# A change to a kernel

A Trainium2 kernel in raw Bass. Each change is traced through the code before it is run; then its result is given, and at the end why.

## The inputs

From the reference program:

~~~python
D_MODEL = 1024
BATCH = 1
SEQ = 512
DEPTH = 2
DEC_BATCH = 8
DEC_SEQ = 16
PAST_LEN = 256
CHUNK = 64
Q_BLOCK = 128
N_A = DEPTH // 2
N_B = DEPTH - N_A
SB_HEADS = 16
SB_HEAD_DIM = D_MODEL // SB_HEADS
SB_WIDTH = SB_HEADS * SB_HEAD_DIM
DA_HEADS = 8
DA_HEAD_DIM = D_MODEL // (2 * DA_HEADS)
DA_V_DIM = 2 * DA_HEAD_DIM
DA_WIDTH = DA_HEADS * DA_V_DIM
DA_QK_WIDTH = DA_HEADS * 2 * DA_HEAD_DIM
ROT_DIM = DA_HEAD_DIM // 4
ROPE_THETA = 500000.0
NORM_EPS = 1e-6
MASK_VALUE = -1e30
kernel_name = "yoco_stickbreak_diffattn_stream_step"
_drawn_inputs = setup_inputs
def setup_inputs(seed: int = 0) -> dict:
    key = jax.random.key(seed)
    ks = jax.random.split(key, 32)
    f32 = jnp.float32
    D = D_MODEL
    sd = D ** -0.5
    def nrm(k, shape, s=1.0):
        return jax.random.normal(k, shape, f32) * s
    def gain(k, shape):
        return 1.0 + 0.05 * jax.random.normal(k, shape, f32)
    return {
        "x_prompt": nrm(ks[0], (BATCH, SEQ, D)),
        "x_sample": nrm(ks[1], (DEC_BATCH, DEC_SEQ, D)),
        "c_prompt": nrm(ks[2], (BATCH, D)),
        "c_sample": nrm(ks[3], (DEC_BATCH, D)),
        "cache_a_k": nrm(ks[4], (N_A, DEC_BATCH, PAST_LEN, SB_HEADS, SB_HEAD_DIM)),
        "cache_a_v": nrm(ks[5], (N_A, DEC_BATCH, PAST_LEN, SB_HEADS, SB_HEAD_DIM)),
        "cache_b_k": nrm(ks[6], (DEC_BATCH, PAST_LEN, DA_HEADS, 2, DA_HEAD_DIM)),
        "cache_b_v": nrm(ks[7], (DEC_BATCH, PAST_LEN, DA_HEADS, DA_V_DIM)),
        "ln_pre_a": gain(ks[8], (N_A, D)),
        "ln_post_a": gain(ks[9], (N_A, D)),
        "mod_w_a": nrm(ks[10], (N_A, D, 3 * D), sd),
        "mod_b_a": nrm(ks[11], (N_A, 3 * D), 0.02),
        "w_in_a": nrm(ks[12], (N_A, D, 4 * SB_WIDTH), sd),
        "w_out_a": nrm(ks[13], (N_A, SB_WIDTH, D), SB_WIDTH ** -0.5),
        "ln_kv": gain(ks[14], (D,)),
        "mod_w_kv": nrm(ks[15], (D, 2 * D), sd),
        "mod_b_kv": nrm(ks[16], (2 * D,), 0.02),
        "w_kv_b": nrm(ks[17], (D, DA_QK_WIDTH + DA_WIDTH), sd),
        "ln_pre_b": gain(ks[18], (N_B, D)),
        "ln_post_b": gain(ks[19], (N_B, D)),
        "mod_w_b": nrm(ks[20], (N_B, D, 3 * D), sd),
        "mod_b_b": nrm(ks[21], (N_B, 3 * D), 0.02),
        "w_in_b": nrm(ks[22], (N_B, D, DA_QK_WIDTH + DA_WIDTH), sd),
        "w_out_b": nrm(ks[23], (N_B, DA_WIDTH, D), DA_WIDTH ** -0.5),
        "lambda_q1": nrm(ks[24], (N_B, DA_HEAD_DIM), 0.1),
        "lambda_k1": nrm(ks[25], (N_B, DA_HEAD_DIM), 0.1),
        "lambda_q2": nrm(ks[26], (N_B, DA_HEAD_DIM), 0.1),
        "lambda_k2": nrm(ks[27], (N_B, DA_HEAD_DIM), 0.1),
        "subln_b": gain(ks[28], (N_B, DA_V_DIM)),
    }
def setup_inputs(seed=0):
    import zlib
    import numpy as np
    out = dict(_drawn_inputs(seed))
    spreads = {}
    factors = {'mod_b_kv': 2.701, 'lambda_q1': 5.746, 'lambda_k1': 8.0}
    for name, (base, spread) in spreads.items():
        noise = np.random.default_rng([zlib.crc32(name.encode()), seed]).standard_normal(out[name].shape)
        drawn = base * np.exp(spread * noise) if base else spread * noise
        out[name] = __import__('jax').numpy.asarray(drawn.astype(out[name].dtype))
    for name, factor in factors.items():
        out[name] = (out[name] * factor).astype(out[name].dtype)
    return out
~~~

## The kernel

This version passes the check below. Parts that the changes do not touch are left out, as marked.

~~~python
import math
from contextlib import ExitStack
import numpy as np
import concourse.bass as bass
from concourse import mybir
from concourse.alu_op_type import AluOpType as ALU
F32 = mybir.dt.float32
BF16 = mybir.dt.bfloat16
F32R = mybir.dt.float32r
ACT = mybir.ActivationFunctionType
AX = mybir.AxisListType
P = 128
D = 1024
KT = D // P
SEQ = 512
NT = SEQ // P
NSEQ = 8
NEW = 16
TT = NT + 1
TOK = TT * P
PAST = 256
PK = PAST // P
KEYS = PAST + NEW
PAIRS = 8
HD = 64
NC = 512
# ... lines 27 to 33 left out
HEAD = 8
# ... lines 35 to 65 left out
def build(nc, i, o):
    ctx = ExitStack()
    with ctx:
        def sb(name, shape, dt=F32):
            return ctx.enter_context(nc.sbuf_tensor(name, shape, dt))
        def sem(name):
            return ctx.enter_context(nc.semaphore(name))
# ... lines 73 to 78 left out
        X, RA, RB, RC, RD, KN = (region(20) for _ in range(6))
        WR, RH = region(16), region(5)
# ... lines 81 to 84 left out
        def sub(r, a, n):
            return r[:, int(a * KB):int(a * KB) + n]
        def cut(r, a, /, **dims):
            names = " ".join(dims)
            return sub(r, a, math.prod(dims.values())).rearrange(f"p ({names}) -> p {names}", **dims)
# ... lines 90 to 95 left out
        G = [sb(f"gate_{l}", [P, 2, D]) for l in "ab"]
# ... lines 97 to 109 left out
        yvar = sb("yvar", [P, 3, TT])
# ... lines 111 to 116 left out
        gvec = [[sub(X, 8 * l + 4 * b, D) for b in range(2)] for l in range(2)]
        def msum(pos):
            return sub(RH, 3, NC) if pos % 2 == 0 else sub(RC, 16, NC) if pos < 4 else sub(X, 16, NC)
        xh, h32a = tok(KN), feat(RB)
        kT, qT, gT, v, knat, qnat = feat(RA), feat(RB), feat(RC), tok(RD), tok(KN), tok(RC)
        xh2, hkv32, hb32 = tok(RC), feat(RD), feat(RB)
        kbT, qbT, vb, kbn, qbn, obuf = feat(RA), feat(RB), tok(RD), tok(KN), tok(X), tok(X)
        ysb = tok(KN)
        junk = [sub(RH, 2 * b, NC) for b in range(2)]
        qz = cut(WR, 8, b=2, h=2, n=NC)
        AT = cut(KN, 0, h=2, j=NT, q=NC)
        vst = cut(KN, 16, b=2, j=NT, n=P)
        beta, stay, ex = cut(X, 0, b=4, n=NC), cut(X, 8, b=4, n=NC), cut(X, 16, b=2, n=NC)
        pr, wT = cut(KN, 0, b=2, c=2, n=NC), cut(KN, 8, b=2, n=NC)
        kc = [cut(KN, 8 * b, k=PK, n=D) for b in range(2)]
        vc = [cut(RD, 8 * b, k=PK, n=D) for b in range(2)]
        vnew = [sub(KN, 16, D), sub(RD, 16, D)]
        ktc = [cut(X, 8.5 * b, k=PAIRS, n=KEYS) for b in range(2)]
        qb = cut(X, 17, k=PAIRS, n=32)
# ... lines 136 to 142 stand in the diff
        swT = cut(KN, 18, k=3, n=WTW)
        gate0 = G[0][:, :, :].rearrange("p a n -> p (a n)")
        spr, cmat, osb = cut(gate0, 0, g=2, n=KEYS), cut(gate0, 3, g=2, n=P), cut(gate0, 4, b=2, n=2 * P)
        sq = cut(gate0, 0, b=2, n=D)
        ps = [ctx.enter_context(nc.psum_tensor(f"bank{b}", [P, NC], F32)) for b in range(8)]
        caches = {
# ... lines 149 to 151 left out
            "bv": i["cache_b_v"].rearrange("s (k p) h d -> s p k (h d)", p=P),
        }
        out_p = {
# ... lines 155 to 158 left out
            "bv": o["bv_p"].rearrange("b (t p) h d -> p (b t) (h d)", p=P),
# ... lines 160 to 168 left out
        bv_rows = o["bv_s"].rearrange("s q h d -> s q (h d)")
        o_scratch, x_scratch = i["o_scratch"], i["x_scratch"]
# ... lines 171 to 179 left out
        A0, YA, B0, YB = 0, 6, 8, 14
        dst_of = {"ak": knat, "av": v, "aq": qnat, "bk": kbn, "bv": vb, "bq": qbn}
        freed, count = {}, {"act": 0, "dve": 0}
        for ci, (kind, _, _) in enumerate(chunks):
# ... lines 184 to 198 left out
        s_const, s_mask, s_x, s_c, s_vec = sem("const_in"), sem("mask_in"), sem("x_in"), sem("c_in"), sem("vectors_in")
        s_maskb, s_silu_c, s_cz, s_lam, s_lamx, s_sub = (sem(n) for n in (
            "masks_cast", "silu_c", "c_zeroed", "lambda_dots", "lambda_exp", "subln_scaled"))
        s_gb, s_first = sem("gate_vectors_in"), [sem(f"first_in{n}") for n in range(4)]
        s_w, s_mw = [sem(f"weights_in{b}") for b in range(2)], [sem(f"mod_weights_in{b}") for b in range(2)]
        s_whi, s_wlo, s_wu = sem("w_high"), sem("w_low"), sem("w_slot_used")
        s_mu, s_macc, s_msum, s_mout, s_mdone = (sem(n) for n in (
            "mod_slot_used", "mod_first_summed", "mod_partial_read", "mod_out", "mod_read"))
        s_dve = sem("dve_chain")
        s_ss, s_var, s_sqrt, s_xh = sem("squares_summed"), sem("variance"), sem("sqrt_done"), sem("normed_ready")
        s_tr, s_trA, s_trV = sem("transposed"), sem("transposed_read_act"), sem("transposed_read_dve")
        s_pj, s_pjA, s_pjV = sem("projected"), sem("projected_read_act"), sem("projected_read_dve")
# ... lines 211 to 218 stand in the diff
        s_ghi, s_glo, s_g, s_gr = ([sem(f"g_{n}_{l}") for l in "ab"] for n in ("w_high", "w_low", "projected", "read"))
        a_qz, a_vst, a_z, a_sig, a_ex, a_mul, a_t, a_at, a_av, a_or = (sem("a_" + n) for n in (
            "q_staged", "v_staged", "z_ready", "sigmoids", "scanned", "a_ready", "t_ready", "at_ready", "o_ready", "o_read"))
        c_kt, c_krA, c_krV, c_q, c_z, c_sig, c_ex, c_mul, c_t, c_at, c_av, c_or = (sem("c_" + n) for n in (
            "k_transposed", "k_read_act", "k_read_dve", "q_staged", "z_ready", "sigmoids", "scanned",
            "a_ready", "t_ready", "at_ready", "o_ready", "o_read"))
        c_k, c_v, c_vn = ([sem(f"c_{n}_in{b}") for b in range(2)] for n in ("k", "v", "vnew"))
# ... lines 226 to 236 stand in the diff
            ci, s = divmod(n, SL)
            if s == SL - 1:
                eng.wait_ge(s_pj, TT * (ci + 1))
            else:
                eng.wait_ge(s_wu, (SL - 1) * ci + s + 1)
        def wait_read(eng, ci, t):
            for e, v_ in freed[ci, t]:
                eng.wait_ge({"act": s_pjA, "dve": s_pjV}[e], v_)
# ... lines 245 to 248 left out
        GROUPS = [("s", 0), ("s", 1)] + [("p", k) for k in range(KT)]
        tr_of, uses = {}, []
        for st in STAGES:
            tr_of[st] = []
            for g, (kind, k) in enumerate(GROUPS):
                affine = st in ("xa", "xb")
                engines = ["dve"] if (affine and kind == "s") or st == "og" else ["act", "dve"] if st == "xb" \
# ... lines 256 to 268 left out
        def tr_dst(dst, g):
            kind, k = GROUPS[g]
# ... lines 271 to 290 left out
        def _(sp):
            sp.dma_start(cin, i["cT"]).then_inc(s_c, 16)
            sp.dma_start(const[:, :], i["consts"]).then_inc(s_const, 16)
            sp.dma_start(first[0], i["mod_w_a"][0].rearrange("(k p) n -> p k n", p=P)[:, :, 0:NC]).then_inc(s_first[0], 16)
# ... lines 295 to 313 left out
            for l, (bias, ln) in enumerate(((i["mod_b_a"], i["ln_post_a"]), (i["mod_b_b"], i["ln_post_b"]))):
                sp.dma_start(gvec[l][0], bias[0, 2 * D:3 * D].partition_broadcast(P)).then_inc(s_gb, 16)
# ... lines 316 to 343 left out
            with sp.Fori(0, NSEQ // 2) as it:
                for b in range(2):
                    s = it * 2 + b
                    sp.wait_ge(c_kt, s * 4 + (HEAD - 4))
                    sp.dma_start(kc[b], caches["ak"][s]).then_inc(c_k[b], 16)
                    sp.wait_ge(c_av, s * 2 + (HEAD - 2))
                    sp.dma_start(vc[b], caches["av"][s]).then_inc(c_v[b], 16)
                    sp.dma_start(vnew[b][0:NEW, :], av_rows[s]).then_inc(c_vn[b], 16)
            sp.wait_ge(c_z, HEAD + 2 * NSEQ)
            sp.dma_start(x[:, 0:NT, :], i["x_prompt"].rearrange("b (t p) n -> p (b t) n", p=P)).then_inc(s_xr, 16)
            sp.dma_start(x[:, NT, :], i["x_sample"].rearrange("s q n -> (s q) n")).then_inc(s_xr, 16)
            for n in range(SL * YA + 2, SL * B0 + 2):
                load(n)
            for t in range(TT):
                sp.wait_ge(s_x2, t + 1)
                sp.dma_start(x_scratch[:, t, :], x[:, t, :]).then_inc(s_xs, 16)
            for n in range(SL * B0 + 2, SL * YB):
                load(n)
            gates(1, SL * YB)
            sp.wait_ge(s_glo[1], HEAD + PAIRS)
            load(SL * YB)
            load(SL * YB + 1)
            sp.wait_ge(b_or, HEAD + NT * PAIRS)
            sp.wait_ge(s_stored["bv"], 32)
            with sp.Fori(0, NSEQ // 2) as it:
                for b in range(2):
# ... lines 370 to 379 stand in the diff
            sp.dma_start(x[:, :, :], x_scratch).then_inc(s_xr, 16)
            for n in range(SL * YB + 2, SL * len(chunks)):
                load(n)
            for t in range(TT):
                sp.wait_ge(s_x2, TT + t + 1)
                sp.dma_start(out_p["y"][:, t, :] if t < NT else out_s["y"], x[:, t, :]).then_inc(s_out, 16)
            sp.wait_ge(s_out, 16 * TT)
# ... lines 387 to 393 stand in the diff
                zeros[0] += 1
                nc.gpsimd.memset(a, 0.0).then_inc(s_zero, 1)
                pool.wait_ge(s_zero, zeros[0])
            def store(name, src, ci):
# ... lines 398 to 400 left out
            def stage_q(p, b, src, done, scores, per):
                pool.wait_ge(scores, p * per + (HEAD - per))
                for h in range(2):
                    rows = slice(HD * h, HD * (h + 1))
                    nc.gpsimd.tensor_copy(qz[rows, b, h, :], src[rows, p, 0:SEQ]).then_inc(done, 1)
                    pool.wait_ge(done, p * 2 + (HEAD + h + 1))
            def stage_new(s, b, kt_src, q_src, kt_dst, q_dst, done, z_done):
                pool.wait_ge(z_done, s * 2 + HEAD)
                new = bass.ds(s * NEW + SEQ, NEW)
                copies = [(kt_dst[b][:, :, PAST:KEYS], kt_src[:, :, new]), (q_dst[0:HD, :, 0:NEW], q_src[0:HD, :, new]),
                          (q_dst[HD:P, :, NEW:32], q_src[HD:P, :, new])]
                for n, (dst, src) in enumerate(copies):
                    nc.gpsimd.tensor_copy(dst, src).then_inc(done, 1)
                    pool.wait_ge(done, s * 3 + (HEAD + n + 1))
# ... lines 415 to 423 left out
            with pool.Fori(0, PAIRS // 2) as it:
                for b in range(2):
# ... lines 426 to 428 left out
                    nc.gpsimd.tensor_copy(vst[:, b], v[:, 0:NT, bass.ts(p, P)]).then_inc(a_vst, 1)
                    pool.wait_ge(a_vst, p + (HEAD + 1))
            pool.wait_ge(a_or, HEAD + PAIRS)
            zero(qb)
            with pool.Fori(0, NSEQ // 2) as it:
                for b in range(2):
                    stage_new(it * 2 + b, b, kT, qT, ktc, qb, c_q, c_z)
            pool.wait_ge(s_rot, 1)
            store("bk", kbn, 9)
            store("bv", vb, 11)
# ... lines 439 to 443 left out
                zero(qz[0:HD, b, 1, :])
            with pool.Fori(0, PAIRS // 2) as it:
                for b in range(2):
                    stage_q(it * 2 + b, b, qbT, b_qz, b_s, NT)
# ... lines 448 to 471 stand in the diff
            nc.scalar.activation(cT[:, :, 0:ROWS], cin, ACT.Silu).then_inc(s_silu_c, 1)
            act.wait_ge(s_lam, 1)
            nc.scalar.activation(small[:, 2:4], small[:, 0:2], ACT.Exp).then_inc(s_lamx, 1)
            def square_sums(stage, dst, ready):
                for t in range(TT):
                    ready(t)
                    nc.scalar.activation(dst[:, t, :], x[:, t, :], ACT.Square,
# ... lines 479 to 492 left out
            def read(ci):
                kind, c = chunks[ci][0], chunks[ci][2]
                for t in range(TT):
                    for e, v_ in freed[ci, t]:
# ... lines 497 to 499 left out
                        if kind[0] == "y":
                            act.wait_ge(s_pjA, v_ - 1)
# ... lines 502 to 515 left out
            def read_transposes(stage, dst):
                for g, (n, es) in enumerate(tr_of[stage]):
                    if "act" in es:
                        act.wait_ge(s_tr, n + 1)
                        nc.scalar.activation(tr_dst(dst, g), tr_bank(n, g), ACT.Copy).then_inc(s_trA, 1)
# ... lines 521 to 537 left out
            def g_high(l, p, b):
                act.wait_ge(s_gw[l][b], (p - b) * 8 + 16)
                act.wait_ge(s_g[l], p * 2 + (HEAD - 2))
                nc.scalar.activation(whl[:, b, 0, :], wraw[b], ACT.Copy).then_inc(s_ghi[l], 1)
            def read_g(l, p, half):
                act.wait_ge(s_g[l], p * 2 + (HEAD + half + 1))
                nc.scalar.activation(gT[:, p, 320 * half:320 * (half + 1)], ps[7][:, 0:320], ACT.Copy).then_inc(s_gr[l], 1)
# ... lines 545 to 547 left out
            def sig(p, u):
# ... lines 549 to 552 left out
                nc.scalar.activation(stay[:, u % 4, 0:w], ps[u % 4][:, 0:w], ACT.Sigmoid, scale=-SCALE).then_inc(a_sig, 1)
            def read_at(p, u):
# ... lines 555 to 558 left out
                nc.scalar.activation(AT[:, h, 0:q + 1, P * q:P * (q + 1)],
                                     ps[4 + u % 2][:, 0:P * (q + 1)].rearrange("p (j n) -> p j n", j=q + 1),
                                     ACT.Copy).then_inc(a_at, 1)
# ... lines 562 to 586 left out
            def sig_s(s):
                for g in range(2):
# ... lines 589 to 591 left out
                    nc.scalar.activation(sstay[:, g, :], ps[2 + g][:, 0:KEYS], ACT.Sigmoid, scale=-SCALE).then_inc(c_sig, 1)
            def sample_a(s, b, more):
                if more:
                    read_k(ktc, c_kt, c_krA, s + 1, 1 - b)
                for g in range(2):
# ... lines 597 to 599 left out
                    nc.scalar.activation(sAT[0:NEW, g, 2, :], ps[4 + g][0:NEW, 2 * P:3 * P], ACT.Copy).then_inc(c_at, 1)
# ... lines 601 to 611 left out
            act.wait_ge(s_gr[0], HEAD + 2 * PAIRS)
# ... lines 613 to 618 left out
            def y_root(layer):
                act.wait_ge(s_yv, layer + 1)
                nc.scalar.activation(yvar[:, 2, :], yvar[:, 1, :], ACT.Sqrt).then_inc(s_ysr, 1)
            y_root(0)
            square_sums(1, xh2, lambda t: act.wait_ge(s_x2, t + 1))
# ... lines 624 to 630 left out
            act.wait_ge(s_xs, 16 * TT)
            stream(B0, YB)
            read_transposes("kb", kbT)
            read_transposes("qb", qbT)
            act.wait_ge(s_stored["bk"], 32)
            wait_stage_read(act, "qb")
            def exps(p, u):
                w = P * (NT - u)
                act.wait_ge(b_nb, p * NT + (HEAD + u + 1))
                act.wait_ge(b_t, p * NT + (HEAD + u - 1))
                for c in range(2):
                    nc.scalar.activation(pr[:, u % 2, c, 0:w], ps[2 * (u % 2) + c][:, 0:w], ACT.Exp,
                                         bias=small[:, 16 + 4 * u + c:17 + 4 * u + c], scale=SCALE,
                                         accum_out=small[:, 32 + 4 * u + c:33 + 4 * u + c]).then_inc(b_p, 1)
            def read_wt(p, u):
                w = P * (NT - u)
                act.wait_ge(b_t, p * NT + (HEAD + u + 1))
                act.wait_ge(b_o, p * NT + (HEAD + u - 1))
                nc.scalar.activation(wT[:, u % 2, 0:w], ps[4 + u % 2][:, 0:w], ACT.Copy).then_inc(b_wt, 1)
            def read_o(p, u):
                act.wait_ge(b_o, p * NT + (HEAD + u + 1))
# ... lines 652 to 678 stand in the diff
            pair_b(PAIRS - 2, 0, True)
            pair_b(PAIRS - 1, 1, False)
            def exps_s(s):
                for g in range(2):
                    act.wait_ge(d_nb, s * 2 + (HEAD + g + 1))
                    act.wait_ge(d_wt, s + HEAD)
                    nc.scalar.activation(spr[:, g, :], ps[2 + g][:, 0:KEYS], ACT.Exp, bias=small[:, 18 + g:19 + g],
                                         scale=SCALE, accum_out=small[:, 20 + g:21 + g]).then_inc(d_p, 1)
            def sample_b(s, b, more):
                if more:
                    read_k(ktcb, d_kt, d_krA, s + 1, 1 - b)
                act.wait_ge(d_wt, s + (HEAD + 1))
                act.wait_ge(d_o, s + HEAD)
                nc.scalar.activation(swT[:, 0:2, 0:P], ps[4][:, 0:2 * P].rearrange("p (k n) -> p k n", k=2), ACT.Copy)
                nc.scalar.activation(swT[0:NEW, 2, 0:P], ps[4][0:NEW, 2 * P:3 * P], ACT.Copy).then_inc(d_wtr, 1)
# ... lines 694 to 701 stand in the diff
            exps_s(0)
            with act.Fori(0, NSEQ // 2 - 1) as it:
                for b in range(2):
                    sample_b(it * 2 + b, b, True)
            sample_b(NSEQ - 2, 0, True)
# ... lines 707 to 713 stand in the diff
                    act.wait_ge(s_oin, 16)
                if t >= 2:
                    act.wait_ge(s_oss, t - 1)
                nc.scalar.activation(sq[:, t % 2, :], obuf[:, t, :], ACT.Square).then_inc(s_osq, 1)
# ... lines 718 to 723 left out
            stream(YB, len(chunks))
            y_root(1)
        @block.vector
        def _(dve):
# ... lines 728 to 732 left out
            for s in (a_ex, a_mul, a_or, c_ex, c_mul, c_or, c_krV, b_mx, b_nb, b_rc, b_c1, b_w, d_mx, d_nb, d_rc, d_rs,
                      d_cm, d_krV, *s_glo):
                dve.sem_inc(s, HEAD)
            nc.vector.memset(cT[:, :, ROWS:32], 0.0).then_inc(s_cz, 1)
            def norm(stage, dst):
                a, b = TT * stage, TT * (stage + 1)
                dve.wait_ge(s_ss, b)
                nc.vector.tensor_scalar(ss[:, a:b], ss[:, a:b], 1.0 / D, EPS, ALU.mult, ALU.add).then_inc(s_var, 1)
# ... lines 741 to 753 left out
            def finish_task(n):
# ... lines 755 to 757 left out
                if c < 4:
                    vi = {"a": 0, "kv": 2, "b": 4}[group] + c // 2
                    k = slice(4 * (c % 2), 4 * (c % 2) + 4)
                    dst = modT[:, vi, k, :]
                    bias = biasT[:, vi, k].unsqueeze(2).to_broadcast([P, 4, ROWS])
                    src = ps[7][:, 0:4 * ROWS].rearrange("p (k r) -> p k r", k=4)
                    if vi % 2 == 0:
                        nc.vector.tensor_tensor(dst, src, bias, ALU.add).then_inc(s_mdone, 1)
                    else:
# ... lines 767 to 769 left out
                        nc.vector.tensor_tensor(dst, dst, ln, ALU.mult).then_inc(s_mdone, 1)
                else:
                    layer = 0 if group == "a" else 1
                    half = slice(NC * (c - 4), NC * (c - 3))
                    dve.wait_ge(s_gb, 64)
                    dst = G[layer][:, r, half]
                    link(nc.vector.tensor_tensor(dst, ps[7][:, :], gvec[layer][0][:, half], ALU.add))
                    nc.vector.tensor_tensor(dst, dst, gvec[layer][1][:, half], ALU.mult).then_inc(s_mdone, 1)
# ... lines 778 to 787 left out
            def read(ci):
                kind, c = chunks[ci][0], chunks[ci][2]
                for t in range(TT):
                    for e, v_ in freed[ci, t]:
                        if e != "dve":
                            continue
                        dve.wait_ge(s_pj, TT * ci + t + 1)
                        if kind[0] == "y":
                            dst = ysb[:, t, NC * c:NC * (c + 1)]
# ... lines 797 to 803 stand in the diff
                    if n + 1 < SL * c1:
                        w_low(n + 1)
                    todo = tasks_of(ci - 1) if ci < YA else []
                    if s < len(todo):
# ... lines 808 to 816 left out
                    if n == SL * 10 - 1:
                        wait_chunk_read(dve, 9)
                        rotate(kbn, WR[:, 8 * KB:16 * KB])
            dve.wait_ge(s_vec, 64)
            link(nc.vector.tensor_tensor(lamv[:, 0:3:2, :], lamv[:, 0:3:2, :], lamv[:, 1:4:2, :], ALU.mult))
            nc.vector.tensor_reduce(small[:, 0:2], lamv[:, 0:3:2, :], AX.X, ALU.add).then_inc(s_lam, 1)
# ... lines 823 to 857 left out
            def read_transposes(stage, dst):
                for g, (n, es) in enumerate(tr_of[stage]):
                    if "dve" in es:
                        dve.wait_ge(s_tr, n + 1)
                        nc.vector.tensor_copy(tr_dst(dst, g), tr_bank(n, g)).then_inc(s_trV, 1)
            def rotate(a, tmp):
# ... lines 864 to 874 left out
                nc.vector.tensor_tensor(x2, tm[2], tm[0], ALU.add).then_inc(s_rot, 1)
# ... lines 876 to 881 left out
            def g_low(l, p, b):
                dve.wait_ge(s_ghi[l], p + (HEAD + 1))
                nc.vector.tensor_tensor(whl[:, b, 1, :], wraw[b], whl[:, b, 0, :].bitcast(F32), ALU.subtract)\
                    .then_inc(s_glo[l], 1)
            def scan(p, u):
                w = P * (UNITS[u][1] + 1)
                dve.wait_ge(a_sig, p * 8 + (HEAD + u + 1))
# ... lines 889 to 892 left out
            def mul(p, u):
# ... lines 894 to 896 left out
                nc.vector.tensor_tensor(b, b, ex[:, u % 2, 0:w - 1], ALU.mult).then_inc(a_mul, 1)
            def pair_a(p, b, more):
# ... lines 899 to 910 left out
                nc.vector.tensor_copy(qT[:, p, 0:SEQ], ps[6][:, :]).then_inc(a_or, 1)
# ... lines 912 to 931 left out
            def scans_s(s):
                for g in range(2):
                    dve.wait_ge(c_sig, s * 2 + (HEAD + g + 1))
# ... lines 935 to 938 left out
                for g in range(2):
                    dve.wait_ge(c_ex, s * 2 + (HEAD + g + 1))
                    bt = sbeta[:, g, 0:KEYS - 1]
                    nc.vector.tensor_tensor(bt, bt, sex[:, g, 0:KEYS - 1], ALU.mult).then_inc(c_mul, 1)
# ... lines 943 to 962 left out
            for k in range(KT):
                dve.wait_ge(s_gact, k + 1)
                nc.vector.tensor_tensor(qT[:, k, :], qT[:, k, :], gT[:, k, :], ALU.mult).then_inc(s_gate, 1)
# ... lines 966 to 969 left out
            def residual(layer):
                dve.wait_ge(s_pjA, freed[(YA, YB)[layer] + 1, TT - 1][0][1])
                link(nc.vector.tensor_tensor(yvar[:, 0, :], ysq[:, 0, :], ysq[:, 1, :], ALU.add))
                nc.vector.tensor_scalar(yvar[:, 1, :], yvar[:, 0, :], 1.0 / D, EPS, ALU.mult, ALU.add).then_inc(s_yv, 1)
                dve.wait_ge(s_ysr, layer + 1)
                link(nc.vector.reciprocal(yvar[:, 0, :], yvar[:, 2, :]))
# ... lines 976 to 988 stand in the diff
            for g, (n, es) in enumerate(tr_of["xb"]):
                dve.wait_ge(s_tr, n + 1)
                if GROUPS[g][0] == "p":
                    dve.wait_ge(s_trA, tr_done(n, "act"))
# ... lines 993 to 998 left out
            dve.wait_ge(s_xs, 16 * TT)
            stream(B0, YB)
            wait_chunk_read(dve, 13)
            rotate(qbn, WR[:, 8 * KB:16 * KB])
            read_transposes("kb", kbT)
            read_transposes("qb", qbT)
            dve.wait_ge(s_stored["bk"], 32)
            def maxes(p, u):
                w = P * (NT - u)
                mx, nb = small[:, 12:14], small[:, 16 + 4 * u:18 + 4 * u]
                dve.wait_ge(b_s, p * NT + (HEAD + u + 1))
                dve.wait_ge(b_nb, p * NT + (HEAD + u))
                for c in range(2):
                    ins = nc.vector.tensor_reduce(small[:, 12 + c:13 + c], ps[2 * (u % 2) + c][:, 0:w], AX.X, ALU.max)
                ins.then_inc(b_mx, 1)
                dve.wait_ge(b_mx, p * NT + (HEAD + u + 1))
                nc.vector.tensor_scalar(nb, mx, -SCALE, None, ALU.mult).then_inc(b_nb, 1)
            def combine(p, u):
                w = P * (NT - u)
                l, r, c1 = 32 + 4 * u, 34 + 4 * u, 48 + u
                dve.wait_ge(b_p, p * (2 * NT) + (HEAD + 2 * u + 2))
                dve.wait_ge(b_or, p * NT + (HEAD + u + 1 - NT))
                nc.vector.reciprocal(small[:, r:r + 2], small[:, l:l + 2]).then_inc(b_rc, 1)
                dve.wait_ge(b_rc, p * NT + (HEAD + u + 1))
                nc.vector.scalar_tensor_tensor(small[:, c1:c1 + 1], small[:, l:l + 1], small[:, r + 1:r + 2], neglam[:, :],
                                               ALU.mult, ALU.mult).then_inc(b_c1, 1)
                dve.wait_ge(b_c1, p * NT + (HEAD + u + 1))
# ... lines 1026 to 1047 stand in the diff
            pair_b(PAIRS - 2, 0, True)
            pair_b(PAIRS - 1, 1, False)
            def soft_s(s):
                for g in range(2):
                    dve.wait_ge(d_s, s * 2 + (HEAD + g + 1))
                    nc.vector.tensor_reduce(small[:, 16 + g:17 + g], ps[2 + g][:, 0:KEYS], AX.X, ALU.max).then_inc(d_mx, 1)
                    dve.wait_ge(d_mx, s * 2 + (HEAD + g + 1))
                    nc.vector.tensor_scalar(small[:, 18 + g:19 + g], small[:, 16 + g:17 + g], -SCALE, None, ALU.mult)\
                        .then_inc(d_nb, 1)
                for g in range(2):
                    dve.wait_ge(d_p, s * 2 + (HEAD + g + 1))
                    nc.vector.reciprocal(small[:, 22 + g:23 + g], small[:, 20 + g:21 + g]).then_inc(d_rc, 1)
                    dve.wait_ge(d_rc, s * 2 + (HEAD + g + 1))
                    nc.vector.tensor_tensor(small[:, 24 + g:25 + g], small[:, 22 + g:23 + g], sgn[:, :], ALU.mult).then_inc(d_rs, 1)
                    dve.wait_ge(d_rs, s * 2 + (HEAD + g + 1))
                    nc.vector.tensor_scalar(cmat[:, g, :], const[:, C_PAIR + P * g:C_PAIR + P * (g + 1)],
                                            small[:, 24 + g:25 + g], None, ALU.mult).then_inc(d_cm, 1)
            dve.wait_ge(b_or, HEAD + NT * PAIRS)
# ... lines 1066 to 1074 left out
            for t in range(TT):
                dve.wait_ge(s_osq, t + 1)
                nc.vector.tensor_reduce(small[:, 8 * t:8 * t + 8], sq[:, t % 2, :].rearrange("p (h e) -> p h e", h=PAIRS),
                                        AX.X, ALU.add).then_inc(s_oss, 1)
            dve.wait_ge(s_oss, TT)
            nc.vector.tensor_scalar(small[:, 0:40], small[:, 0:40], 1.0 / P, EPS, ALU.mult, ALU.add).then_inc(s_ov, 1)
# ... lines 1081 to 1096 left out
        def _(pe):
            for s in (a_z, a_t, a_av, c_kt, c_z, c_t, c_av, b_s, b_t, b_o, d_kt, d_s, d_wt, d_o, *s_g):
                pe.sem_inc(s, HEAD)
# ... lines 1100 to 1140 left out
            def transposes(stage, src, ready=None, after=None):
                for g, (n, es) in enumerate(tr_of[stage]):
# ... lines 1143 to 1146 left out
                    kind, k = GROUPS[g]
# ... lines 1148 to 1190 left out
            def gate(l, p, b, n):
                half, kq = divmod(n, 4)
                if n == 0:
                    pe.wait_ge(s_glo[l], p + (HEAD + 1))
                if kq == 0:
                    pe.wait_ge(s_gr[l], p * 2 + (HEAD + half))
                w = [whl[:, b, a, :].rearrange("p (k n) -> p k n", k=KT) for a in range(2)]
                for k in (2 * kq, 2 * kq + 1):
                    tt = slice(320 * half, 320 * (half + 1))
                    last = parts(ps[7][:, 0:320], (w[0][:, k, :], w[1][:, k, :]), (hhi[:, k, tt], hlo[:, k, tt]),
                                 k == 0, k == KT - 1)
                if kq == 3:
                    last.then_inc(s_g[l], 1)
# ... lines 1204 to 1207 left out
            def scores_a(p, b, u):
                h, q = UNITS[u]
                w = P * (q + 1)
                if u < 2:
                    pe.wait_ge(a_qz, p * 2 + (HEAD + u + 1))
                pe.wait_ge(a_sig, p * 8 + (HEAD + u - 3))
                mm(ps[u % 4][:, 0:w], qz[:, b, h, P * q:P * (q + 1)], kT[:, p, 0:w], start=True, stop=True)
                mm(ps[u % 4][:, P * q:w], identb, mask_sb, start=False, stop=True, skip_group_check=True).then_inc(a_z, 1)
            def turn_a(p, u):
                h, q = UNITS[u]
                pe.wait_ge(a_mul, p * 8 + (HEAD + u + 1))
                pe.wait_ge(a_at, p * 8 + (HEAD + u - 1))
# ... lines 1220 to 1222 left out
            def values_a(p, b):
                pe.wait_ge(a_at, p * 8 + (HEAD + 8))
                pe.wait_ge(a_vst, p + (HEAD + 1))
# ... lines 1226 to 1249 left out
            def turn_k(kcs, k_in, ready, done, s, b):
                pe.wait_ge(k_in[b], (s - b) * 8 + 16)
# ... lines 1252 to 1270 left out
            def sample_a(s, b, more):
                if more:
                    turn_k(kc, c_k, c_kt, (c_krA, c_krV), s + 1, 1 - b)
                for g in range(2):
                    pe.wait_ge(c_mul, s * 2 + (HEAD + g + 1))
                    pe.wait_ge(c_at, s * 2 + (HEAD + g - 1))
# ... lines 1277 to 1284 left out
                for g in range(2):
                    pe.wait_ge(c_at, s * 2 + (HEAD + g + 1))
# ... lines 1287 to 1294 left out
            pe.wait_ge(s_gr[0], HEAD + 2 * PAIRS)
# ... lines 1296 to 1303 left out
            pe.wait_ge(c_at, HEAD + 2 * NSEQ)
            pe.wait_ge(c_krA, HEAD + 2 * NSEQ)
# ... lines 1306 to 1318 left out
            def scores_b(p, b, u):
                q = NT - 1 - u
                w = P * (q + 1)
                if u == 0:
                    pe.wait_ge(b_qz, p * 2 + (HEAD + 2))
                pe.wait_ge(b_p, p * (2 * NT) + (HEAD + 2 * u - 2))
                for c in range(2):
                    mm(ps[2 * (u % 2) + c][:, 0:w], qz[:, b, c, P * q:P * (q + 1)], kbT[:, p, 0:w], start=True, stop=True)
                    last = mm(ps[2 * (u % 2) + c][:, P * q:w], identb, mask_da, start=False, stop=True, skip_group_check=True)
                last.then_inc(b_s, 1)
            def turn_b(p, u):
                pe.wait_ge(b_w, p * NT + (HEAD + u + 1))
                pe.wait_ge(b_wt, p * NT + (HEAD + u - 1))
                for j in range(NT - u):
                    last = tp(ps[4 + u % 2][:, P * j:P * (j + 1)], pr[:, u % 2, 0, P * j:P * (j + 1)], ident)
                last.then_inc(b_t, 1)
            def values_b(p, u):
                pe.wait_ge(b_wt, p * NT + (HEAD + u + 1))
                pe.wait_ge(b_or, p * NT + (HEAD + u))
                for j in range(NT - u):
                    last = mm(ps[6][:, 0:P], wT[:, u % 2, P * j:P * (j + 1)], vb[:, j, bass.ts(p, P)],
# ... lines 1340 to 1367 stand in the diff
                for b in range(2):
                    pair_b(it * 2 + b, b, True)
            pair_b(PAIRS - 2, 0, True)
            pair_b(PAIRS - 1, 1, False)
            def sample_b(s, b, more):
                if more:
                    turn_k(kcb, d_k, d_kt, (d_krA, d_krV), s + 1, 1 - b)
                pe.wait_ge(d_cm, s * 2 + (HEAD + 2))
                pe.wait_ge(d_wtr, s + HEAD)
                for k in range(3):
                    w = P if k < 2 else NEW
                    for g in range(2):
                        last = mm(ps[4][0:w, P * k:P * (k + 1)], spr[:, g, P * k:P * k + w], cmat[:, g, :],
                                  start=g == 0, stop=g == 1)
# ... lines 1382 to 1389 stand in the diff
                    for k in range(3):
# ... lines 1391 to 1397 stand in the diff
            pe.wait_ge(s_zero, 11)
            pe.wait_ge(b_or, HEAD + NT * PAIRS)
            turn_k(kcb, d_k, d_kt, (d_krA, d_krV), 0, 0)
            scores_s(0, ktcb, 0, qbb, (d_krA, d_krV), d_q, d_s, d_p, False)
            with pe.Fori(0, NSEQ // 2 - 1) as it:
# ... lines 1403 to 1406 left out
            pe.wait_ge(d_or, HEAD + NSEQ)
            transposes("og", obuf, lambda t: pe.wait_ge(s_og, TT - t))
            wait_stage_read(pe, "og")
            for ci in range(YB, len(chunks)):
                project(ci, "yb")
_OUTS = [("y_p", (1, SEQ, D)), ("y_s", (NSEQ, NEW, D)), ("ak_p", (1, 1, SEQ, 16, HD)), ("av_p", (1, 1, SEQ, 16, HD)),
         ("bk_p", (1, SEQ, 8, 2, HD)), ("bv_p", (1, SEQ, 8, P)), ("ak_s", (1, NSEQ, NEW, 16, HD)),
         ("av_s", (1, NSEQ, NEW, 16, HD)), ("bk_s", (NSEQ, NEW, 8, 2, HD)), ("bv_s", (NSEQ, NEW, 8, P))]
def kernel(**inputs):
# ... lines 1416 to 1431 left out
    ins = {n: nc.dram_tensor(f"in_{n}", x.shape, F32, kind="ExternalInput").ap() for n, x in arrays.items()}
    outs = {n: nc.dram_tensor(f"out_{n}", shape, F32, kind="ExternalOutput").ap() for n, shape in _OUTS}
    ins["x_scratch"] = nc.dram_tensor("x_scratch", (P, TT, D), F32, kind="Internal").ap()
    ins["o_scratch"] = nc.dram_tensor("o_scratch", (NSEQ, NEW, 2, 4, P), F32, kind="Internal").ap()
# ... lines 1436 to 1438 left out
~~~

## The check

Each version is built for the chip and then run in the instruction-level simulator with its race detector on. The run must end, and the outputs must be finite and agree with the reference within bounds. A version can fail by a data race, a semaphore race, a deadlock, NaN or inf, wrong values, a read of memory that it has not written, or a refusal by the build. The simulator fills memory that was never written with NaN and refuses most reads of bytes that still belong to an earlier tile.

## Change 1, to the kernel above

~~~diff
--- before.py
+++ after.py
@@ -136,7 +136,8 @@
         sbeta, sstay, sex = (cut(WR, 8 + 2.25 * b, g=2, n=KEYS) for b in range(3))
         sAT = cut(RH, 0, g=2, k=3, n=P)
         kcb = [cut(RD, 8 * b, k=PK, n=D) for b in range(2)]
-        vcb, vnewb = cut(WR, 8, k=PK, n=D), sub(RD, 16, D)
+        vcb = [kbT[:, 4 * b:4 * b + 4, 0:SEQ].rearrange("p (k c) n -> p k c n", c=2) for b in range(2)]
+        vnewb = [qbT[:, 2 * b:2 * b + 2, 0:SEQ] for b in range(2)]
         ktcb = [cut(KN, 8.5 * b, k=PAIRS, n=KEYS) for b in range(2)]
         qbb = cut(KN, 17, k=PAIRS, n=32)
         WTW = P + NEW
@@ -211,8 +212,8 @@
         s_hhi, s_hlo = sem("h_high"), sem("h_low")
         s_stored = {n: sem("stored_" + n) for n in ("ak", "av", "bk", "bv")}
         s_rot = sem("rotated")
-        s_yv, s_ysr, s_yt, s_x2, s_xr, s_xs = (sem(n) for n in (
-            "y_variance", "y_sqrt", "y_scaled", "x_updated", "x_back", "x_spilled"))
+        s_yv, s_ysr, s_x2, s_xr, s_xs = (sem(n) for n in (
+            "y_variance", "y_sqrt", "x_updated", "x_back", "x_spilled"))
         s_gact, s_gate = sem("gate_silu"), sem("gated")
         s_zero = sem("zeroed")
         s_gw = [[sem(f"g_weights_in{l}{b}") for b in range(2)] for l in "ab"]
@@ -226,11 +227,11 @@
         b_qz, b_s, b_mx, b_nb, b_p, b_rc, b_c1, b_w, b_t, b_wt, b_o, b_or = (sem("b_" + n) for n in (
             "q_staged", "s_ready", "max", "neg_max", "p_ready", "reciprocal", "coefficient", "w_ready", "t_ready",
             "wt_ready", "o_ready", "o_read"))
-        (d_v, d_vn, d_kt, d_krA, d_krV, d_q, d_s, d_mx, d_nb, d_p, d_rc, d_rs, d_cm, d_wt, d_wtr, d_o, d_or, d_out, d_left) = (
-            sem("d_" + n) for n in ("v_in", "vnew_in", "k_transposed", "k_read_act", "k_read_dve", "q_staged", "s_ready",
+        (d_kt, d_krA, d_krV, d_q, d_s, d_mx, d_nb, d_p, d_rc, d_rs, d_cm, d_wt, d_wtr, d_o, d_or) = (
+            sem("d_" + n) for n in ("k_transposed", "k_read_act", "k_read_dve", "q_staged", "s_ready",
                                     "max", "neg_max", "p_ready", "reciprocal", "row_scale", "combiner", "wt_ready",
-                                    "wt_read", "o_ready", "o_read", "o_out", "o_left"))
-        d_k = [sem("d_k_in0"), sem("d_k_in1")]
+                                    "wt_read", "o_ready", "o_read"))
+        d_k, d_v, d_vn, d_out = ([sem(f"d_{n}{b}") for b in range(2)] for n in ("k_in", "v_in", "vnew_in", "o_out"))
         s_osq, s_oss, s_ov, s_osr, s_og, s_oin, s_out = (sem(n) for n in (
             "o_squares", "o_sums", "o_var", "o_sqrt", "o_scaled", "o_sample_in", "y_stored"))
         def wait_slot_used(eng, n):
@@ -370,10 +371,12 @@
                     s = it * 2 + b
                     sp.wait_ge(d_kt, s * 4 + (HEAD - 4))
                     sp.dma_start(kcb[b], caches["bk"][s]).then_inc(d_k[b], 16)
-                    sp.wait_ge(d_o, s + HEAD)
-                    sp.dma_start(vcb, caches["bv"][s]).then_inc(d_v, 16)
-                    sp.dma_start(vnewb[0:NEW, :], bv_rows[s]).then_inc(d_vn, 16)
-            sp.wait_ge(d_out, 16 * 4 * NSEQ)
+                    sp.wait_ge(d_o, s + (HEAD - 1))
+                    for k in range(PK):
+                        sp.dma_start(vcb[b][:, k], caches["bv"][s, :, k].rearrange("p (c n) -> p c n", c=2)).then_inc(d_v[b], 16)
+                    sp.dma_start(vnewb[b][0:NEW], bv_rows[s].rearrange("q (c n) -> q c n", c=2)).then_inc(d_vn[b], 16)
+            for b in range(2):
+                sp.wait_ge(d_out[b], HEAD + 16 * 4 * NSEQ // 2)
             sp.dma_start(obuf[:, NT, :].rearrange("p (g j n) -> p g j n", g=2, j=4),
                          o_scratch.rearrange("s q g j n -> (s q) g j n")).then_inc(s_oin, 16)
             sp.wait_ge(s_tr, tr_of["og"][-1][0] + 1)
@@ -387,7 +390,7 @@
             sp.wait_ge(s_stored["bk"], 32)
         @block.gpsimd
         def _(pool):
-            for s in (a_qz, a_vst, c_q, b_qz, d_q, d_left):
+            for s in (a_qz, a_vst, c_q, b_qz, d_q):
                 pool.sem_inc(s, HEAD)
             zeros = [0]
             def zero(a):
@@ -448,24 +451,12 @@
             pool.wait_ge(b_or, HEAD + NT * PAIRS)
             zero(qbb)
             zero(swT[:, :, P:WTW])
-            def rows_out(s, b):
-                pool.wait_ge(d_or, s + (HEAD + 1))
-                for j in range(4):
-                    pool.dma_start(o_scratch[s][:, :, j, :],
-                                   osb[32 * j:32 * j + NEW, b].rearrange("p (g n) -> p g n", g=2)).then_inc(d_out, 16)
-                pool.wait_ge(d_out, s * 64 + 64)
-                pool.sem_inc(d_left, 1)
-            stage_new(0, 0, kbT, qbT, ktcb, qbb, d_q, d_s)
-            with pool.Fori(0, NSEQ // 2 - 1) as it:
-                for b in range(2):
-                    stage_new(it * 2 + (b + 1), 1 - b, kbT, qbT, ktcb, qbb, d_q, d_s)
-                    rows_out(it * 2 + b, b)
-            stage_new(NSEQ - 1, 1, kbT, qbT, ktcb, qbb, d_q, d_s)
-            rows_out(NSEQ - 2, 0)
-            rows_out(NSEQ - 1, 1)
+            with pool.Fori(0, NSEQ // 2) as it:
+                for b in range(2):
+                    stage_new(it * 2 + b, b, kbT, qbT, ktcb, qbb, d_q, d_s)
         @block.scalar
         def _(act):
-            for s in (a_sig, a_at, c_sig, c_krA, c_at, b_p, b_wt, b_or, d_p, d_krA, d_wtr, d_or, *s_ghi, *s_gr):
+            for s in (a_sig, a_at, c_sig, c_krA, c_at, b_p, b_wt, b_or, d_p, d_krA, d_wtr, d_or, *d_out, *s_ghi, *s_gr):
                 act.sem_inc(s, HEAD)
             act.wait_ge(s_c, 16)
             act.wait_ge(s_cz, 1)
@@ -652,27 +643,22 @@
                 nc.scalar.activation(obuf[:, NT - 1 - u, bass.ts(p, P)], ps[6][:, 0:P], ACT.Copy,
                                      scale=small[:, 34 + 4 * u:35 + 4 * u]).then_inc(b_or, 1)
             def pair_b(p, b, more):
-                read_wt(p, 0)
-                exps(p, 2)
-                if more:
-                    g_high(1, p + 1, 1 - b)
-                read_wt(p, 1)
-                read_o(p, 0)
-                exps(p, 3)
-                read_g(1, p, 0)
-                read_wt(p, 2)
-                read_o(p, 1)
-                if more:
-                    exps(p + 1, 0)
-                read_wt(p, 3)
-                read_o(p, 2)
-                if more:
-                    exps(p + 1, 1)
+                for u in range(NT):
+                    if u < NT - 1:
+                        exps(p, u + 1)
+                    elif more:
+                        exps(p + 1, 0)
+                    read_wt(p, u)
+                    if u:
+                        read_o(p, u - 1)
+                    if u == 0 and more:
+                        g_high(1, p + 1, 1 - b)
+                    if u == 1:
+                        read_g(1, p, 0)
+                read_o(p, NT - 1)
                 read_g(1, p, 1)
-                read_o(p, 3)
             g_high(1, 0, 0)
             exps(0, 0)
-            exps(0, 1)
             with act.Fori(0, PAIRS // 2 - 1) as it:
                 for b in range(2):
                     pair_b(it * 2 + b, b, True)
@@ -694,8 +680,12 @@
                 if more:
                     exps_s(s + 1)
                 act.wait_ge(d_o, s + (HEAD + 1))
-                act.wait_ge(d_left, s + (HEAD - 1))
+                act.wait_ge(d_out[b], (s - b) * 32 + HEAD)
                 nc.scalar.activation(osb[:, b], ps[5][:, 0:2 * P], ACT.Copy).then_inc(d_or, 1)
+                act.wait_ge(d_or, s + (HEAD + 1))
+                for j in range(4):
+                    act.dma_start(o_scratch[s][:, :, j, :],
+                                  osb[32 * j:32 * j + NEW, b].rearrange("p (g n) -> p g n", g=2)).then_inc(d_out[b], 16)
             act.wait_ge(b_or, HEAD + NT * PAIRS)
             act.wait_ge(b_w, HEAD + NT * PAIRS)
             read_k(ktcb, d_kt, d_krA, 0, 0)
@@ -707,7 +697,8 @@
             sample_b(NSEQ - 1, 1, False)
             act.wait_ge(s_gr[1], HEAD + 2 * PAIRS)
             w_high(SL * YB)
-            act.wait_ge(d_out, 16 * 4 * NSEQ)
+            for b in range(2):
+                act.wait_ge(d_out[b], HEAD + 16 * 4 * NSEQ // 2)
             act.wait_ge(d_wt, HEAD + NSEQ)
             for t in range(TT):
                 if t == NT:
@@ -797,7 +788,11 @@
                             dve.wait_ge(s_pjA, freed[ci, t][0][1])
                         else:
                             dst = dst_of[kind][:, t, NC * (c % 2):NC * (c % 2 + 1)]
-                        nc.vector.tensor_copy(dst, ps[t][:, :]).then_inc(s_pjV, 1)
+                        if kind[0] == "y":
+                            gate = G[int(ci >= YB)][:, int(t == NT), NC * c:NC * (c + 1)]
+                            nc.vector.tensor_tensor(dst, ps[t][:, :], gate, ALU.mult).then_inc(s_pjV, 1)
+                        else:
+                            nc.vector.tensor_copy(dst, ps[t][:, :]).then_inc(s_pjV, 1)
             def stream(c0, c1):
                 for n in range(SL * c0, SL * c1):
                     ci, s = divmod(n, SL)
@@ -976,13 +971,8 @@
                 dve.wait_ge(s_xr, 32 + 16 * layer)
                 dve.wait_ge(s_pjV, freed[(YA, YB)[layer] + 1, TT - 1][1][1])
                 for t in range(TT):
-                    nc.vector.scalar_tensor_tensor(ysb[:, t, :], ysb[:, t, :], yvar[:, 0, t:t + 1],
-                                                   G[layer][:, int(t == NT), :], ALU.mult, ALU.mult).then_inc(s_yt, 1)
-                    if t >= 1:
-                        dve.wait_ge(s_yt, layer * TT + t)
-                        nc.vector.tensor_tensor(x[:, t - 1, :], x[:, t - 1, :], ysb[:, t - 1, :], ALU.add).then_inc(s_x2, 1)
-                dve.wait_ge(s_yt, layer * TT + TT)
-                nc.vector.tensor_tensor(x[:, NT, :], x[:, NT, :], ysb[:, NT, :], ALU.add).then_inc(s_x2, 1)
+                    nc.vector.scalar_tensor_tensor(x[:, t, :], ysb[:, t, :], yvar[:, 0, t:t + 1], x[:, t, :],
+                                                   ALU.mult, ALU.add).then_inc(s_x2, 1)
             residual(0)
             norm(1, xh2)
             w_low(SL * B0)
@@ -1026,22 +1016,17 @@
                 nc.vector.scalar_tensor_tensor(pr[:, u % 2, 0, 0:w], pr[:, u % 2, 1, 0:w], small[:, c1:c1 + 1],
                                                pr[:, u % 2, 0, 0:w], ALU.mult, ALU.add).then_inc(b_w, 1)
             def pair_b(p, b, more):
-                maxes(p, 2)
-                combine(p, 1)
-                if more:
-                    g_low(1, p + 1, 1 - b)
-                maxes(p, 3)
-                combine(p, 2)
-                if more:
-                    maxes(p + 1, 0)
-                combine(p, 3)
-                if more:
-                    maxes(p + 1, 1)
-                    combine(p + 1, 0)
+                for u in range(NT):
+                    combine(p, u)
+                    if u < 2:
+                        maxes(p, u + 2)
+                    elif more:
+                        maxes(p + 1, u - 2)
+                    if u == 0 and more:
+                        g_low(1, p + 1, 1 - b)
             g_low(1, 0, 0)
             maxes(0, 0)
             maxes(0, 1)
-            combine(0, 0)
             with dve.Fori(0, PAIRS // 2 - 1) as it:
                 for b in range(2):
                     pair_b(it * 2 + b, b, True)
@@ -1340,28 +1325,17 @@
                               start=j == 0, stop=j == NT - 1 - u)
                 last.then_inc(b_o, 1)
             def pair_b(p, b, more):
-                gate(1, p, b, 0)
-                turn_b(p, 0)
-                scores_b(p, b, 2)
-                gate(1, p, b, 1)
-                turn_b(p, 1)
-                values_b(p, 0)
-                gate(1, p, b, 2)
-                scores_b(p, b, 3)
-                gate(1, p, b, 3)
-                turn_b(p, 2)
-                values_b(p, 1)
-                gate(1, p, b, 4)
-                if more:
-                    scores_b(p + 1, 1 - b, 0)
-                gate(1, p, b, 5)
-                turn_b(p, 3)
-                values_b(p, 2)
-                gate(1, p, b, 6)
-                if more:
-                    scores_b(p + 1, 1 - b, 1)
-                gate(1, p, b, 7)
-                values_b(p, 3)
+                for u in range(NT):
+                    if u < 2:
+                        scores_b(p, b, u + 2)
+                    elif more:
+                        scores_b(p + 1, 1 - b, u - 2)
+                    gate(1, p, b, 2 * u)
+                    turn_b(p, u)
+                    if u:
+                        values_b(p, u - 1)
+                    gate(1, p, b, 2 * u + 1)
+                values_b(p, NT - 1)
             scores_b(0, 0, 0)
             scores_b(0, 0, 1)
             with pe.Fori(0, PAIRS // 2 - 1) as it:
@@ -1382,8 +1356,8 @@
                 last.then_inc(d_wt, 1)
                 if more:
                     scores_s(s + 1, ktcb, 1 - b, qbb, (d_krA, d_krV), d_q, d_s, d_p, False)
-                pe.wait_ge(d_v, s * 16 + 16)
-                pe.wait_ge(d_vn, s * 16 + 16)
+                pe.wait_ge(d_v[b], (s - b) * 16 + 32)
+                pe.wait_ge(d_vn[b], (s - b) * 8 + 16)
                 pe.wait_ge(d_wtr, s + (HEAD + 1))
                 pe.wait_ge(d_or, s + HEAD)
                 for g in range(2):
@@ -1391,7 +1365,7 @@
                         w = P if k < 2 else NEW
                         for j in range(4):
                             hh = 4 * g + j
-                            v_ = vcb[:, k, P * hh:P * (hh + 1)] if k < 2 else vnewb[0:NEW, P * hh:P * (hh + 1)]
+                            v_ = vcb[b][:, k, g, P * j:P * (j + 1)] if k < 2 else vnewb[b][0:NEW, g, P * j:P * (j + 1)]
                             last = mm(ps[5][32 * j:32 * j + 32, P * g:P * (g + 1)], swT[0:w, k, NEW * hh:NEW * hh + 32], v_,
                                       start=k == 0, stop=k == 2, skip_group_check=True)
                 last.then_inc(d_o, 1)
~~~

### Trace

1. Hunks in order.
- `vcb`, `vnewb`: two slots each, moved to `kbT` rows 4b..4b+3 and `qbT` rows 2b..2b+1, columns 0:512.
- Semaphores: `s_yt`, `d_left` go; `d_v`, `d_vn`, `d_out` become pairs.
- sp sample loop: waits on `d_o`, three V DMAs per sequence, two final `d_out` waits.
- Pool: `rows_out` removed, one `stage_new` loop.
- ACT: HEAD added to `d_out`; `pair_b` reordered; output DMAs issued from ACT; `d_out` waits before `sq`.
- DVE: y eviction multiplies by `G`; residual fused; `pair_b` reordered.
- PE: `pair_b` reordered; new V waits and operands (banks 0 to 6, bank 7 for the gate).

2. Shapes of the V slots. `kbT` is 8 rows of 640 columns, 5120 fp32, the whole 20 KB region. `vcb[b]` is [128, 2, 2, 512]: row 4b+2k+c. Head hh = 4g+j sits at model column 128·hh, hence c = g and offset 128·j, which is `vcb[b][:, k, g, P * j:P * (j + 1)]`. The DMA source `p (c n) -> p c n` with c=2 matches. `vnewb[b][0:NEW, g, ...]` likewise. Each matmul operand is a contiguous 128-column run starting at partition 0.

3. Does the V load overwrite live data? `stage_new` reads `new = bass.ds(s * NEW + SEQ, NEW)`, columns 512 to 639 only, disjoint from 0:512. The prompt columns of `kbT` are read by `scores_b`, those of `qbT` by `stage_q`. Before the loop sp executes `sp.wait_ge(b_or, HEAD + NT * PAIRS)`; each `b_or` follows values, turn, exps and scores of its unit, and scores follow `b_qz`. All those readers are finished. Closed. The output transposes start after `pe.wait_ge(d_or, HEAD + NSEQ)`, which follows every `d_o`.

4. Slot counts. At s=0 sp needs `d_o` 7, at s=1 8, both given by HEAD. At s=2 it needs 9: sequence 0 finished with slot 0. At s=7 it needs 14, sequence 5 finished. PE waits `(s - b) * 16 + 32`: s=0 32, s=2 64, s=7 (b=1) 128; two DMAs of 16 for each of four visits give 128. `d_vn`: 16, 32, 64 against four times 16. Could a later DMA's early increments fill a wait, as the Trainium skill's DMA page warns for a shared semaphore? The next DMAs on that slot are issued only after `d_o` of the previous user, which follows PE's full wait; the two DMAs sharing it are awaited together. Closed.

5. sp progress. Does s=2 block? It needs `d_kt` 12 (K of 0 turned) and then `d_o` 9. PE's `sample_b(0)` turns K of 1, issued in the previous trip. `sample_b(1)` turns K of 2, issued before any wait for `d_o` 10. No cycle.

6. Output rows on ACT. Per slot HEAD is 8 and each visit adds 64. `(s - b) * 32 + HEAD`: s=0 8, s=2 72, s=6 200 = 8+3·64. So `osb[:, b]` is rewritten only after all four DMAs of s−2. The new DMA waits `d_or` at s+HEAD+1, completion of ACT's own copy, as needed since issue order proves nothing. Final waits: 8+256 = 264, equal to 8+4·64, on sp before it reads `o_scratch` and on ACT before `sq` overlays `osb`.

7. Is mixing 8 into a DMA semaphore a fault? The Trainium skill's DMA rules say the semaphore must be 0 at first DMA use with waits at multiples of 16; here it is 8 at first use. The increments themselves remain 16, and every threshold is 8 plus a full multiple of 64, reachable only when all earlier DMAs have landed. ACT adds the 8 before issuing any DMA. No printed line makes a wait pass early or never; whether the builder objects is not shown. This stays a residual risk.

8. Pool. `stage_new(s)` waits `d_s` at 2s+8, i.e. scores of s−1 done, so `qbb` and `ktcb[b]` are free. `d_q` counts run HEAD+3s+n+1 as before. The d_out and d_left waits that went with `rows_out` are replaced by step 6.

9. y eviction. `tensor_tensor(dst, ps[t], gate, mult)` has one PSUM input, legal on VectorE. Chunks 6, 7 select `G[0]`, 14, 15 select `G[1]`, columns NC·c as in `dst`; row 1 for t=4. Does the gate corrupt the variance? DVE waits `s_pjA` for the same tile before reading the bank, so ACT's read comes first; ACT's square lines are left out, but `ysq` was formed before DVE wrote `ysb` by that order. `gate0` is overlaid by `spr`, `cmat`, `osb` only in the layer-b sample phase, after chunks 6 and 7. `G` is written during the early tasks, `ci < YA`; the read comes later, behind PE's projection.

10. Residual. x = (ysb·rstd)+x equals the old product order up to rounding, the gate being already in `ysb`. Waits kept: `s_xr` for x, `s_pjV` for `ysb`, `link(...reciprocal` for `yvar`. `s_x2` still gains 5 per layer. Old `s_yt` protected the read of `ysb` by the add, now gone. Reuse of KN: `s_xs` at 80 follows all five `s_x2`. Output equals in1 at the same addresses, element by element.

11. `pair_b`, PE against ACT against DVE, p=0. PE has scores 0, 1; DVE maxes 0, 1; ACT exps 0. Trip u=0: scores 2 needs `b_p` 10, exps 0: met. turn 0 needs combine 0, whose input is exps 0. ACT exps 1 needs `b_nb` 10 from the prologue. read_wt 0 follows turn 0, then g_high(1); DVE maxes 2 needs scores 2, issued ahead of turn 0; g_low(1) needs g_high.
u=1: scores 3 needs exps 1; combine 1 likewise; exps 2 needs maxes 2 and turn 0; values 0 needs read_wt 0; read_g 0 needs gate 3. The last is after values 0 on PE, and ACT reads o 0 first: consistent.
u=2: scores(1,0) needs `b_p` 14, exps 2; its `b_qz` depends on scores of pair −1. gate 4 needs read_g 0; exps 3 needs maxes 3 and turn 1.
u=3: scores(1,1) needs exps 3; turn 3 needs combine 3; exps(1,0) needs maxes(1,0) and turn 2, all issued earlier. Then gate 7, values 3, read_o 3, read_g 1.

12. Next pair and end. Pair 1 gate 0 needs `s_glo` 10 (g_low(1)) and `s_gr` 10 (both reads of pair 0): met. combine(1,0) needs `b_or` 9. Pair 7 skips the p+1 work on all three engines alike. No cycle.

13. Do overlapping buffers stay safe in that order? `pr[:, u % 2]` is refilled by exps after `b_t` of u−2, itself after `b_w`. `wT` refilled after `b_o` of u−2. Banks 4/5 wait `b_wt` of u−2, bank 6 waits `b_or` of u−1. Banks 0 to 3 wait exps of u−2, and exps wait `b_nb`, so DVE and ACT do not read a bank together. `small` column 32 is rewritten by exps(p+1,0) after turn 2, later than combine 0; columns 34.. wait `b_or`; nb column 16 is rewritten by maxes(p+1,0) after `b_s`, which follows exps 2. Closed.

14. Weighing. No data race, early wait or cycle was found. The riskiest new access is the V load into `kbT` and `qbT`, closed by `sp.wait_ge(b_or, HEAD + NT * PAIRS)` and the column split at 512. The remaining doubt is the offset of 8 in `d_out`, whose arithmetic holds. The forecast is a pass.

Verdict before the run: it passes the check (chance of passing: 80 in 100).

### Result

The version passed the check.

## Why change 1 passed

A near version deadlocked:

~~~text
DeadlockException: Deadlock detected!
simulate(): machine quiescent with 17 timeline(s) still parked — deadlock:
  Core 0: PE waits for ACT, ACT waits for PE.
  The program has branches, so an instruction said to be still to come may never run.
  Core 0: PE is stuck at I-7837 (Matmult, kernel.py:1088): g_read_b (Sem165) is 8 and must be >= 9. ACT I-1957 (Activation, kernel.py:535) would add 1, but comes 6 instructions after I-1934, where ACT is stuck; 7 more instructions would add to it.
[cut]
~~~

From that version to this one:

~~~diff
--- before.py
+++ after.py
@@ -654,5 +654,5 @@
                     if u == 0 and more:
                         g_high(1, p + 1, 1 - b)
-                    if u == 2:
+                    if u == 1:
                         read_g(1, p, 0)
                 read_o(p, NT - 1)
~~~

The reordered pair loops hold because ACT empties the gate's bank 7 before PE needs it again. On PE, trip u=1 ends with gate piece 3, which signals `s_g`. Trip u=2 issues gate piece 4 ahead of `turn_b(p, 2)`. Piece 4 executes `pe.wait_ge(s_gr[l], p * 2 + (HEAD + half))` with half=1, so pair 0 needs 9 while the head start gives 8. ACT supplies that increment through `if u == 1:` and `read_g(1, p, 0)`. Before it, ACT needs nothing from PE later than turn 1 and values 0, and the read itself needs the `s_g` of piece 3; all of these are issued on PE before piece 4.

The near version reads at u == 2, after `read_wt(p, 2)`. That read waits `b_t` 11, which only turn 2 supplies, and turn 2 stands behind piece 4 on PE. The message shows PE at `g_read_b (Sem165) is 8 and must be >= 9`, with the missing increment behind ACT's stuck point. It does not name ACT's wait; `read_wt(0, 2)` is likely. Counting that `b_t` wait as the stuck point fits its "6 instructions".

The rule comes from the code: on in-order engine streams, an increment must not stand behind a wait that only the waiting engine's later work can meet. The message confirms the cycle.

The trace in hindsight. Step 11 decided it: "gate 4 needs read_g 0", with ACT's first gate read placed in trip u=1. It lists the edge without showing that turn 2 stands behind gate piece 4, so the fragility went unnamed, and step 14 called the V load the riskiest access. Step 9 rested partly on left-out lines for the square sums, and step 5 on the left-out body of `turn_k`. The result settles step 7's doubt about the builder and simulator: 8 ahead of the DMA increments is accepted. The Trainium skill's DMA rules ask for 0 at first DMA use; the chip's behaviour here is not run.

To carry over. When two engines' loops are reordered around a shared PSUM bank, place the reader's release before any wait on work that the writing engine issues after its own wait for that release. Check it with real counts for the first pair.
